# A change to a kernel

A Trainium2 kernel in Tile. Each change is traced through the code before it is run; then its result is given, and at the end why.

## The inputs

From the reference program:

~~~python
D_MODEL = 1024
BATCH = 1
SEQ = 512
DEPTH = 1
MEM_LEN = 256
POOL_WINDOWS = (2, 4, 8, 16)
POOL_GROUPS = 4
POOL_GROUP_DIM = D_MODEL // 8
POOL_DIM = POOL_GROUPS * POOL_GROUP_DIM
MLA_HEADS = 8
QK_NOPE_DIM = 128
QK_ROPE_DIM = 64
V_HEAD_DIM = 128
Q_LORA_RANK = 384
KV_LORA_RANK = 256
MLA_V_DIM = MLA_HEADS * V_HEAD_DIM
ROPE_THETA = 10000.0
Q_BLOCK = 128
XATTN_HEADS = 4
XATTN_HEAD_DIM = 128
XATTN_DIM = XATTN_HEADS * XATTN_HEAD_DIM
N_BRANCHES = 3
IN_SPLIT_SIZES = (POOL_DIM, Q_LORA_RANK, KV_LORA_RANK, QK_ROPE_DIM, XATTN_DIM, N_BRANCHES * D_MODEL)
D_IN = sum(IN_SPLIT_SIZES)
N_GROUPS = 4
EXPERTS_PER_GROUP = 8
N_EXPERTS = N_GROUPS * EXPERTS_PER_GROUP
TOP_K = 2
D_EXPERT = D_MODEL // 4
MOE_BLOCK = 128
RMS_EPS = 1e-6
NEG_INF = -1e30
kernel_name = "hybrid_pool_mla_memxattn_hmoe"
~~~

The reference program's inputs, by name, type and shape:

~~~text
x: float32 [1, 512, 1024]
mem: float32 [1, 256, 1024]
positions: int32 [1, 512]
mix_norm_g: float32 [1, 1024]
w_in: float32 [1, 1024, 4800]
gate_b: float32 [1, 3, 1024]
q_norm_g: float32 [1, 384]
w_uq: float32 [1, 384, 1536]
kv_norm_g: float32 [1, 256]
w_uk: float32 [1, 256, 1024]
w_uv: float32 [1, 256, 1024]
pool_w: float32 [1, 4, 128, 128]
pool_scale: float32 [1, 512]
mem_norm_g: float32 [1, 1024]
w_mem_kv: float32 [1, 1024, 1024]
w_br_pool: float32 [1, 512, 1024]
w_br_mla: float32 [1, 1024, 1024]
w_br_mem: float32 [1, 512, 1024]
w_out: float32 [1, 1024, 1024]
ffn_norm_g: float32 [1, 1024]
w_router_group: float32 [1, 1024, 4]
b_router_group: float32 [1, 4]
w_router_expert: float32 [1, 1024, 32]
b_router_expert: float32 [1, 32]
w_gate_e: float32 [1, 32, 1024, 256]
w_up_e: float32 [1, 32, 1024, 256]
w_down_e: float32 [1, 32, 256, 1024]
final_norm_g: float32 [1024]
~~~

## The kernel

This version passes the check below.

~~~python
from contextlib import ExitStack
import numpy as np
import concourse.bass as bass
import concourse.tile as tile
from concourse import mybir
from concourse._compat import with_exitstack
F32 = mybir.dt.float32
F32R = mybir.dt.float32r
BF16 = mybir.dt.bfloat16
I32 = mybir.dt.int32
AF = mybir.ActivationFunctionType
OP = mybir.AluOpType
AX = mybir.AxisListType.X
PSUM = bass.MemoryType.PSUM
DRAM = bass.MemoryType.DRAM
T = 512
D = 1024
MEM = 256
KD = 8
HEADS = 8
XHEADS = 4
WINDOWS = (2, 4, 8, 16)
NG = 4
EPG = 8
NE = 32
DE = 256
CAP = 64
EPS = 1e-6
NEG = -1e30
C_IDENT, C_ONES, C_IOTA1, C_TOKS, C_IO4, C_IO32 = 0, 128, 256, 320, 448, 452
C_TOKID, C_TILE, C_INVF, C_SGN, C_CNT, C_END = 484, 488, 492, 493, 494, 558
B_IDENT, B_ONES, B_MASK, B_TRI = 0, 128, 256, 384
P_MIX, P_MEM, P_Q, P_KV, P_PS, P_GB, P_FFN, P_END = 0, 8, 16, 19, 21, 25, 49, 57
@with_exitstack
def trunk_and_moe(ctx, tc, a, out):
    nc = tc.nc
    v, s, g, pe = nc.vector, nc.scalar, nc.gpsimd, nc.tensor
    def pool(name, **kw):
        return tc.tile_pool(name=name, bufs=1, reuse_waits="tile", **kw)
    opened = []
    class Scope:
        def __init__(self, name, **kw):
            self.cm = pool(name, **kw)
            self.p = self.cm.__enter__()
            opened.append(self)
        def close(self):
            self.cm.__exit__(None, None, None)
            opened.remove(self)
    cst = Scope("cst").p
    U = Scope("u").p
    G2s = Scope("g2")
    G2 = G2s.p
    G1s = Scope("g1", side="right")
    G1 = G1s.p
    dram = Scope("dram", space=DRAM).p
    PAs = Scope("pa", space=PSUM)
    PA = PAs.p
    n = [0]
    def nm(b):
        n[0] += 1
        return f"{b}{n[0]}"
    def ut(dt=F32, shape=(128, 512)):
        return U.tile(list(shape), dt, tag="u", name=nm("u"), bufs=25)
    def gt(dt=F32, shape=(128, 512)):
        return G1.tile(list(shape), dt, tag="g", name=nm("g"), bufs=36)
    def mt(dt=F32, shape=(128, 512)):
        return G2.tile(list(shape), dt, tag="m", name=nm("m"), bufs=6)
    def rt(dt=F32, shape=(128, 1024)):
        return U.tile(list(shape), dt, tag="r", name=nm("r"), bufs=3)
    def bank(p, tag, bufs, shape=(128, 512)):
        return p.tile(list(shape), F32, tag=tag, name=nm(tag), bufs=bufs)
    def mmb():
        return bank(PA, "mm", 4)
    K = cst.tile([128, C_END], F32, name="K")
    PR = cst.tile([128, P_END], F32, name="PR")
    KB = cst.tile([128, 512], BF16, name="KB")
    ident = K[:, C_IDENT:C_IDENT + 128]
    ones = K[:, C_ONES:C_ONES + 128]
    eps = cst.tile([128, 1], F32, name="eps")
    wr = cst.tile([128, KD, 36], F32, name="wr")
    brb = cst.tile([128, 36], F32, name="brb")
    sync = nc.sync
    def sub_lo(lo, x, hi, eng):
        eng.tensor_tensor(lo, x, hi.bitcast(F32), op=OP.subtract)
    def split(hi, lo, x, eng=None, scale=None):
        if scale is None:
            s.copy(hi, x)
            sub_lo(lo, x, hi, eng or v)
        else:
            s.activation(hi, x, AF.Copy, scale=scale)
            v.scalar_tensor_tensor(lo, x, scale, hi.bitcast(F32), op0=OP.mult, op1=OP.subtract)
    def rsqrt(dst, ms, inv):
        s.activation(dst, ms, AF.Sqrt, bias=eps[:, 0:1], scale=inv)
        v.reciprocal(dst, dst)
    chunks = [("w_in", c, 1024) for c in range(6)]
    chunks += [("w_in", c, 1024) for c in range(6, 10)]
    chunks += [("w_mk", c, 1024) for c in range(4)] + [("w_mv", c, 1024) for c in range(4)]
    chunks += [("w_in", c, 1024) for c in range(10, 14)]
    chunks += [("w_in", 14 + b * 8 + d, 1024) for b in (1, 0, 2) for d in range(KD)]
    chunks += [("w_bpm", d, 1024) for d in range(KD)]
    chunks += [("w_r_", 0, 384), ("w_v", 0, 512), ("w_qk", 0, 640)]
    for h in range(HEADS):
        if h + 1 < HEADS:
            chunks.append(("w_qk", h + 1, 640))
        if h < 6:
            chunks.append(("w_v", (h + 1) // 2, 512) if h % 2 else ("w_r_", h // 2 + 1, 384))
    chunks += [("w_bl", d, 1024) for d in range(KD)] + [("w_o", d, 1024) for d in range(KD)]
    LD = 3
    class Stream:
        raw, done, at = {}, {}, 0
        nload = nsplit = 0
        def load(self, upto):
            while self.nload < min(upto, len(chunks)):
                name, i, cols = chunks[self.nload]
                r = rt()
                sync.dma_start(r[:, :cols], a[name][i])
                self.raw[self.nload] = r
                self.nload += 1
        def split(self, upto):
            while self.nsplit < min(upto, len(chunks)):
                c = self.nsplit
                self.load(c + 1)
                cols = chunks[c][2]
                r = self.raw.pop(c)
                hi = G2.tile([128, 1024], F32R, tag="wh", name=nm("wh"), bufs=3)
                lo = G2.tile([128, 1024], F32R, tag="wl", name=nm("wl"), bufs=3)
                s.copy(hi[:, :cols], r[:, :cols])
                name = chunks[c][0]
                on_v = name in ("w_bl", "w_o") or c < 2 or (name in ("w_mk", "w_mv") and c % 2)
                sub_lo(lo[:, :cols], r[:, :cols], hi[:, :cols], v if on_v else g)
                self.done[c] = (hi, lo)
                self.nsplit += 1
        def use(self, name, i, ahead=2):
            c = self.at
            assert chunks[c][:2] == (name, i), (chunks[c], name, i)
            self.at += 1
            self.split(c + 1 + ahead)
            self.load(self.nsplit + LD)
            return self.done.pop(c)
    WS = Stream()
    def mm3(ps, terms, start=True, stop=True):
        m = len(terms)
        for i, (lh, ll, rh, rl) in enumerate(terms):
            pe.matmul(ps, lhsT=lh, rhs=rh, start=start and i == 0, stop=False)
            pe.matmul(ps, lhsT=lh, rhs=rl, start=False, stop=False)
        for i, (lh, ll, rh, rl) in enumerate(terms):
            pe.matmul(ps, lhsT=ll, rhs=rh, start=False, stop=stop and i == m - 1)
    def kterms(w, rhs, n=KD, base=0):
        return [(w[0][:, (base + k) * 128:(base + k + 1) * 128], w[1][:, (base + k) * 128:(base + k + 1) * 128], rhs[k][0], rhs[k][1])
                for k in range(n)]
    late = []
    def defer(n, f):
        late.append([n, f])
    def tick():
        for e in late:
            e[0] -= 1
        for e in [e for e in late if e[0] <= 0]:
            late.remove(e)
            e[1]()
    order = tc.manual_schedule()
    order.__enter__()
    sync.dma_start(PR, a["params"])
    g.memset(eps, EPS)
    xs, acc, acc2 = [], None, None
    sqs = []
    for k in range(KD):
        xr = mt()
        sync.dma_start(xr, a["xT"][:, k])
        if k == 0:
            WS.load(1)
        if k == 4:
            WS.load(2)
        h, l = ut(F32R), ut(F32R)
        gk = PR[:, P_MIX + k:P_MIX + k + 1]
        split(h, l, xr, scale=gk)
        if k == 0:
            WS.split(1)
        xs.append((h, l))
        sq = gt()
        if k % 2:
            s.activation(sq, xr, AF.Square)
            if acc is None:
                acc = sq
            else:
                v.tensor_tensor(acc, acc, sq, op=OP.add)
        else:
            g.tensor_tensor(sq, xr, xr, op=OP.mult)
            if acc2 is None:
                acc2 = sq
            else:
                sqs.append(sq)
    sync.dma_start(K, a["consts"])
    for sq in sqs:
        v.tensor_tensor(acc2, acc2, sq, op=OP.add)
    v.tensor_tensor(acc, acc, acc2, op=OP.add)
    rx = gt()
    def unit(name, i, rhs):
        w = WS.use(name, i)
        ps = mmb()
        mm3(ps, kterms(w, rhs))
        tick()
        return ps
    def inproj(c):
        return unit("w_in", c, xs)
    def scaled(ps, alloc, eng=None):
        z = alloc()
        v.tensor_tensor(z, ps, rx, op=OP.mult)
        return z
    def squared(z):
        q = gt()
        s.activation(q, z, AF.Square)
        return q
    def latent_norm(sq):
        ps = mmb()
        for i, q in enumerate(sq):
            pe.matmul(ps, lhsT=ones, rhs=q, start=i == 0, stop=i == len(sq) - 1)
        r = gt()
        rsqrt(r, ps, 1.0 / (128 * len(sq)))
        return r
    def latent_end(zs, r, gcol, res):
        for i, z in enumerate(zs):
            v.scalar_tensor_tensor(z, z, PR[:, gcol + i:gcol + i + 1], r, op0=OP.mult, op1=OP.mult)
            h, l = gt(F32R), gt(F32R)
            split(h, l, z, g)
            res.append((h, l))
    ms = []
    macc = [None]
    def mem_prep(k2):
        mr = mrs[k2]
        h, l = ut(F32R, (128, 2, MEM)), ut(F32R, (128, 2, MEM))
        for j in range(2):
            split(h[:, j], l[:, j], mr[:, j], scale=PR[:, P_MEM + 2 * k2 + j:P_MEM + 2 * k2 + j + 1])
            ms.append((h[:, j], l[:, j]))
        sq = gt()
        s.activation(sq, mr.rearrange("p a b -> p (a b)"), AF.Square)
        if macc[0] is None:
            macc[0] = sq
        else:
            g.tensor_tensor(macc[0], macc[0], sq, op=OP.add)
    mrs = []
    for k2 in range(4):
        mrs.append(gt(F32, (128, 2, MEM)))
    p0 = inproj(0)
    for k2 in range(4):
        sync.dma_start(mrs[k2], a["memT"][:, 2 * k2:2 * k2 + 2])
    pwr = gt()
    sync.dma_start(pwr, a["pool_w"])
    p1 = inproj(1)
    ps = mmb()
    pe.matmul(ps, lhsT=ones, rhs=acc, start=True, stop=True)
    rsqrt(rx, ps, 1.0 / D)
    sync.dma_start(wr, a["w_r"])
    sync.dma_start(brb, a["b_r"].broadcast_to([128, 36]))
    kb, pos, ang = gt(), gt(I32), gt()
    sync.dma_start(kb, a["consts_b"])
    sync.dma_start(pos, a["positions"].broadcast_to([128, T]))
    s.copy(KB, kb)
    v.tensor_copy(ang, pos)
    v.tensor_scalar(ang, ang, K[:, C_INVF:C_INVF + 1], None, op0=OP.mult)
    ckv, cq = [], []
    p2 = inproj(2)
    zk = [scaled(p0, gt), scaled(p1, gt)]
    sk = [squared(z) for z in zk]
    p3 = inproj(3)
    mem_prep(0)
    zq = [scaled(p2, gt)]
    sq_ = [squared(zq[0])]
    p4 = inproj(4)
    mem_prep(1)
    zq.append(scaled(p3, gt))
    sq_.append(squared(zq[1]))
    rk = latent_norm(sk)
    p5 = inproj(5)
    zq.append(scaled(p4, gt))
    sq_.append(squared(zq[2]))
    latent_end(zk, rk, P_KV, ckv)
    yp = [None] * 4
    pw = gt(F32R), gt(F32R)
    split(*pw, pwr, g)
    kr = None
    rm = gt()
    rmp = cst.tile([128, 2], F32, name="rmp")
    for gi, w in enumerate(WINDOWS):
        pu = inproj(6 + gi)
        if gi == 0:
            kr = scaled(p5, gt)
            rq = latent_norm(sq_)
            mem_prep(2)
        if gi == 1:
            mem_prep(3)
        u = scaled(pu, mt)
        if gi == 3:
            st = mmb()
            pe.matmul(st[:, :MEM], lhsT=ones, rhs=macc[0][:, :MEM], start=True, stop=True)
            s.activation(rm[:, :MEM], st[:, :MEM], AF.Sqrt, bias=eps[:, 0:1], scale=1.0 / D)
            st = mmb()
            for j in range(2):
                pe.matmul(st[:, j:j + 1], lhsT=macc[0][:, j * 128:(j + 1) * 128], rhs=ones[:, 0:1], start=True, stop=True)
            rsqrt(rmp, st[:, 0:2], 1.0 / D)
            v.reciprocal(rm[:, :MEM], rm[:, :MEM])
        cur = u
        d = 1
        while d < w:
            nx = mt()
            v.tensor_tensor(nx[:, d:], cur[:, d:], cur[:, :T - d], op=OP.add)
            v.tensor_copy(nx[:, :d], cur[:, :d])
            cur = nx
            d *= 2
        e = w - 1
        v.tensor_tensor(cur[:, :e], cur[:, :e], K[:, C_CNT + 16 * gi:C_CNT + 16 * gi + e], op=OP.mult)
        v.scalar_tensor_tensor(cur, cur, 1.0 / w, u, op0=OP.mult, op1=OP.subtract)
        h, l = mt(F32R), mt(F32R)
        split(h, l, cur, g)
        def mix(gi=gi, h=h, l=l):
            ps = mmb()
            sl = slice(gi * 128, (gi + 1) * 128)
            mm3(ps, [(pw[0][:, sl], pw[1][:, sl], h, l)])
            yh, yl = gt(F32R), gt(F32R)
            split(yh, yl, ps, scale=PR[:, P_PS + gi:P_PS + gi + 1])
            yp[gi] = (yh, yl)
        defer(2, mix)
        if gi == 1:
            latent_end(zq, rq, P_Q, cq)
        if gi == 2:
            g.tensor_tensor(macc[0][:, :MEM], macc[0][:, :MEM], macc[0][:, MEM:], op=OP.add)
    km = []
    for h_ in range(XHEADS):
        w = WS.use("w_mk", h_)
        ps = mmb()
        mm3(ps[:, :MEM], kterms(w, ms))
        tick()
        t = mt()
        v.tensor_tensor(t[:, :MEM], ps[:, :MEM], rm[:, :MEM], op=OP.mult)
        kk = gt(F32R)
        split(kk[:, :MEM], kk[:, MEM:], t[:, :MEM])
        km.append(kk)
    vps = [mmb(), mmb()]
    for c in range(4):
        w = WS.use("w_mv", c)
        for j in range(2):
            js = slice(j * 128, (j + 1) * 128)
            mm3(vps[j], [(ms[2 * c + i][0][:, js], ms[2 * c + i][1][:, js], w[0][:, i * 512:(i + 1) * 512], w[1][:, i * 512:(i + 1) * 512])
                         for i in range(2)], start=c == 0, stop=c == 3)
    vm = []
    for j in range(2):
        h, l = gt(F32R), gt(F32R)
        split(h, l, vps[j], scale=rmp[:, j:j + 1])
        vm.append((h, l))
    xq = []
    for h_ in range(XHEADS):
        z = scaled(inproj(10 + h_), mt)
        h, l = ut(F32R), ut(F32R)
        split(h, l, z, scale=128.0 ** -0.5)
        xq.append((h, l))
    def softmax(S, w):
        st4 = cst.tile([128, 4], F32, tag="st4", name=nm("st4"), bufs=6)
        v.reduce_max(st4[:, 0:1], S[:, :w], axis=AX, negate=True)
        P = mt()
        s.activation(P[:, :w], S[:, :w], AF.Exp, bias=st4[:, 0:1], accum_out=st4[:, 1:2])
        def finish():
            v.reciprocal(st4[:, 2:3], st4[:, 1:2])
            v.tensor_scalar(P[:, :w], P[:, :w], st4[:, 2:3], None, op0=OP.mult)
        return P, finish
    def ptile():
        return G2.tile([128, 1664], F32R, tag="pt", name=nm("pt"), bufs=2)
    G1big = cst.tile([128, KD, T], F32, tag="acc", name="g1big", bufs=1)
    gates = [[None] * KD for _ in range(3)]
    gext = []
    def gate_alloc(b, d):
        if b == 1:
            return G1big[:, d]
        if b == 0 or d == 0:
            return ut()
        if d <= 5:
            return gt()
        if not gext:
            gext.append(ptile())
        return gext[0][:, (d - 6) * 512:(d - 5) * 512].bitcast(F32)
    sig = []
    def gate_units():
        for b in (1, 0, 2):
            for d in range(KD):
                w = WS.use("w_in", 14 + b * 8 + d)
                ps = mmb()
                tm = kterms(w, xs)
                for k, (lh, ll, rh, rl) in enumerate(tm):
                    pe.matmul(ps, lhsT=lh, rhs=rh, start=k == 0, stop=False)
                    pe.matmul(ps, lhsT=lh, rhs=rl, start=False, stop=False)
                    if k == 5:
                        yield
                for k, (lh, ll, rh, rl) in enumerate(tm):
                    pe.matmul(ps, lhsT=ll, rhs=rh, start=False, stop=k == KD - 1)
                t = gate_alloc(b, d)
                v.tensor_tensor(t, ps, rx, op=OP.mult)
                gates[b][d] = t
                c = P_GB + b * 8 + d
                f = (lambda t=t, c=c: s.activation(t, t, AF.Sigmoid, bias=PR[:, c:c + 1]))
                if sig is not None and mem_busy[0]:
                    sig.append(f)
                else:
                    f()
                yield
    mem_busy = [True]
    GU = gate_units()
    def fill():
        next(GU, None)
        tick()
    ym = []
    for h_ in range(XHEADS):
        qh, ql = xq[h_]
        ph, pl = ptile(), ptile()
        Ps = []
        for i in range(4):
            S = bank(PA, "s", 2)
            qs = slice(i * 128, (i + 1) * 128)
            mm3(S[:, :MEM], [(qh[:, qs], ql[:, qs], km[h_][:, :MEM], km[h_][:, MEM:])])
            P, fin = softmax(S, MEM)
            Ps.append(P)
            defer(1, fin)
            if i % 2:
                fill()
        for i in range(4):
            qs = slice(i * 128, (i + 1) * 128)
            tp = bank(PA, "tp", 2, (128, 4, 128))
            for j in range(2):
                pe.transpose(tp[:, j], Ps[i][:, j * 128:(j + 1) * 128], ident)
            dh = ph[:, :1024].rearrange("p (j q) -> p j q", j=2)[:, :, qs]
            dl = pl[:, :1024].rearrange("p (j q) -> p j q", j=2)[:, :, qs]
            split(dh, dl, tp[:, 0:2])
            if i % 2:
                fill()
        ps = mmb()
        hs = slice(h_ * 128, (h_ + 1) * 128)
        mm3(ps, [(vm[j][0][:, hs], vm[j][1][:, hs], ph[:, j * T:(j + 1) * T], pl[:, j * T:(j + 1) * T]) for j in range(2)])
        h, l = gt(F32R), gt(F32R)
        split(h, l, ps)
        ym.append((h, l))
        fill()
    sgn = K[:, C_SGN:C_SGN + 1]
    TWO_PI = 2.0 * np.pi
    c1 = 6.28125
    c2 = 2029.0 / 2 ** 20
    c3 = float(TWO_PI - c1 - c2)
    MAGIC = 12582912.0
    PI_LO = 3.1415925
    def table(quarter):
        t, m = gt(), mt()
        v.tensor_scalar(m, ang, 1.0 / TWO_PI, 0.25 * quarter, op0=OP.mult, op1=OP.add)
        v.tensor_scalar(m, m, MAGIC, -MAGIC, op0=OP.add, op1=OP.add)
        v.scalar_tensor_tensor(t, m, -c1, ang, op0=OP.mult, op1=OP.add)
        v.scalar_tensor_tensor(t, m, -c2, t, op0=OP.mult, op1=OP.add)
        v.scalar_tensor_tensor(t, m, -c3, t, op0=OP.mult, op1=OP.add)
        v.tensor_scalar(t, t, float(np.pi / 2) * quarter, PI_LO, op0=OP.add, op1=OP.min)
        v.tensor_scalar(t, t, -PI_LO, None, op0=OP.max)
        return t
    def swap(src):
        b = mt()
        for q in range(4):
            o = (q ^ 1) * 32
            s.copy(b[q * 32:(q + 1) * 32], src[o:o + 32])
        return b
    cos = table(1)
    fill()
    sin = table(0)
    fill()
    s.activation(cos, cos, AF.Sin)
    s.activation(sin, sin, AF.Sin)
    v.tensor_scalar(sin, sin, sgn, None, op0=OP.mult)
    b = swap(kr)
    v.tensor_tensor(kr, kr, cos, op=OP.mult)
    v.tensor_tensor(b, b, sin, op=OP.mult)
    v.tensor_tensor(kr, kr, b, op=OP.add)
    K2, kl = gt(F32R), gt(F32R)
    split(K2, kl, kr)
    mem_busy[0] = False
    for f in sig:
        f()
    for _ in GU:
        tick()
    part = gates[0]
    for d in range(KD):
        w = WS.use("w_bpm", d)
        res = []
        for j, y in enumerate((yp, ym)):
            ps = mmb()
            mm3(ps, kterms(w, y, 4, 4 * j))
            res.append(ps)
        v.tensor_tensor(part[d], res[0], part[d], op=OP.mult)
        v.tensor_tensor(gates[2][d], res[1], gates[2][d], op=OP.mult)
        g.tensor_tensor(part[d], part[d], gates[2][d], op=OP.add)
        gates[2][d] = None
    scale = 192.0 ** -0.5
    Q2, V, QK, PT, yb = {}, {}, {}, {}, [None] * HEADS
    def proj_r(p):
        w = WS.use("w_r_", p)
        ps = mmb()
        mm3(ps, kterms(w, cq, 3))
        x, b = mt(), swap(ps)
        v.tensor_tensor(x, ps, cos, op=OP.mult)
        g.tensor_tensor(b, b, sin, op=OP.mult)
        g.tensor_tensor(x, x, b, op=OP.add)
        Q2[p] = [gt(F32R), gt(F32R)]
        def rest():
            A, B = Q2[p]
            s.activation(A[0:64], x[0:64], AF.Copy, scale=scale)
            s.activation(B[64:128], x[64:128], AF.Copy, scale=scale)
            v.scalar_tensor_tensor(A[64:128], x[0:64], scale, A[0:64].bitcast(F32), op0=OP.mult, op1=OP.subtract)
            v.scalar_tensor_tensor(B[0:64], x[64:128], scale, B[64:128].bitcast(F32), op0=OP.mult, op1=OP.subtract)
        defer(3, rest)
    def proj_v(p, half, w):
        if half == 0:
            V[p] = []
        ps = mmb().rearrange("p (a b) -> p a b", a=2)
        for i in range(2):
            ts_ = slice((2 * half + i) * 128, (2 * half + i + 1) * 128)
            mm3(ps[:, i], [(ckv[k][0][:, ts_], ckv[k][1][:, ts_], w[0][:, k * 256:(k + 1) * 256], w[1][:, k * 256:(k + 1) * 256])
                           for k in range(2)])
        h, l = ut(F32R, (128, 2, 256)), ut(F32R, (128, 2, 256))
        split(h, l, ps)
        V[p] += [(h[:, 0], l[:, 0]), (h[:, 1], l[:, 1])]
    def proj_q(h_):
        w = WS.use("w_qk", h_)
        ps = mmb()
        mm3(ps, kterms(w, cq, 3))
        qh, ql = ut(F32R), ut(F32R)
        split(qh, ql, ps, scale=scale)
        QK[h_] = [qh, ql, w]
    def proj_k(h_):
        w = QK[h_].pop()
        ps = mmb()
        mm3(ps, kterms(w, ckv, 2, 3))
        kh, kl_ = ut(F32R), ut(F32R)
        split(kh, kl_, ps)
        QK[h_] += [kh, kl_]
    def scores(h_, i):
        qh, ql, kh, kl_ = QK[h_]
        A = Q2[h_ // 2][h_ % 2]
        rb = slice((h_ % 2) * 64, (h_ % 2) * 64 + 64)
        w = (i + 1) * 128
        qs = slice(i * 128, w)
        S = bank(PA, "s", 2)
        mm3(S[:, :w], [(qh[:, qs], ql[:, qs], kh[:, :w], kl_[:, :w])], stop=False)
        pe.matmul(S[:, :w], lhsT=A[:, qs], rhs=K2[:, :w], start=False, stop=False)
        pe.matmul(S[:, :w], lhsT=A[rb, qs], rhs=kl[rb, :w], start=False, stop=False)
        pe.matmul(S[:, i * 128:w], lhsT=KB[:, 0:128], rhs=KB[:, B_MASK:B_MASK + 128], start=False, stop=True)
        P, fin = softmax(S, w)
        PT[h_, i] = P
        defer(1, fin)
    def trans(h_, i):
        P = PT.pop((h_, i))
        if i == 3:
            PT[h_] = (ptile(), ptile())
        ph, pl = PT[h_]
        tp = bank(PA, "tp", 2, (128, 4, 128))
        for j in range(i + 1):
            pe.transpose(tp[:, j], P[:, j * 128:(j + 1) * 128], ident)
        split(score_blocks(ph, i), score_blocks(pl, i), tp[:, :i + 1])
    def mix_v(h_):
        ph, pl = PT.pop(h_)
        vv = V[h_ // 2]
        ps = mmb()
        hs = slice((h_ % 2) * 128, (h_ % 2) * 128 + 128)
        for j in range(4):
            o, wd_ = 512 * j, T - j * 128
            mm3(ps[:, j * 128:], [(vv[j][0][:, hs], vv[j][1][:, hs], ph[:, o:o + wd_], pl[:, o:o + wd_])], start=j == 0, stop=j == 3)
        h, l = gt(F32R), gt(F32R)
        split(h, l, ps)
        yb[h_] = (h, l)
    proj_r(0)
    tick()
    w = WS.use("w_v", 0)
    proj_v(0, 0, w)
    tick()
    proj_v(0, 1, w)
    tick()
    proj_q(0)
    tick()
    proj_k(0)
    tick()
    bl = {}
    def lat(d, ks, stop=False):
        if d not in bl:
            bl[d] = (WS.use("w_bl", d, max(2 - d, 0) if d < 3 else 2), mmb())
        w, ps = bl[d]
        tm = [(w[0][:, k * 128:(k + 1) * 128], w[1][:, k * 128:(k + 1) * 128], yb[k][0], yb[k][1]) for k in ks]
        mm3(ps, tm, start=ks[0] == 0, stop=stop)
    for h_ in range(HEADS):
        last = h_ == HEADS - 1
        scores(h_, 3)
        tick()
        if h_:
            trans(h_ - 1, 0)
        if last:
            lat(0, [0, 1, 2, 3])
        else:
            proj_q(h_ + 1)
        tick()
        if h_:
            mix_v(h_ - 1)
            tick()
        scores(h_, 2)
        tick()
        if last:
            lat(0, [4, 5])
        else:
            proj_k(h_ + 1)
        tick()
        trans(h_, 3)
        scores(h_, 1)
        tick()
        if last:
            lat(0, [6])
            lat(1, [0, 1])
        elif h_ < 6:
            p = h_ // 2 + 1
            if h_ % 2:
                w = WS.use("w_v", p)
                proj_v(p, 0, w)
            else:
                proj_r(p)
        tick()
        trans(h_, 2)
        scores(h_, 0)
        tick()
        if last:
            lat(1, [2, 3, 4])
        elif h_ < 6 and h_ % 2:
            proj_v(p, 1, w)
        tick()
        trans(h_, 1)
    tick()
    lat(1, [5, 6])
    trans(7, 0)
    lat(2, [0, 1, 2])
    mix_v(7)
    lat(2, [3, 4, 5, 6])
    merged = []
    mx = []
    def merge(d):
        ps = bl[d][1]
        t = mt()
        v.tensor_tensor(t, ps, G1big[:, d], op=OP.mult)
        v.tensor_tensor(t, t, part[d], op=OP.add)
        if d < 4:
            h, l = ut(F32R), ut(F32R)
        elif d == 4:
            h, l = ut(F32R), mt(F32R)
        else:
            if not mx:
                mx.extend([ptile(), ptile()])
            h, l = (e[:, (d - 5) * 512:(d - 4) * 512] for e in mx)
        split(h, l, t, v if d == KD - 1 else g)
        merged.append((h, l))
    for d in range(3):
        lat(d, [7], stop=True)
        if d == 0:
            WS.split(WS.at + 1)
        merge(d)
    for d in range(3, KD):
        lat(d, list(range(KD)), stop=True)
        merge(d)
    G1s.close()
    W1 = Scope("w1", side="right").p
    W = {}
    def load_expert(e):
        p, q, b = (W1, "a", 3) if e % 5 < 3 else (W2, "b", 2)
        gu = p.tile([128, KD, 2 * DE], F32, tag="gu" + q, name=nm("gu"), bufs=b)
        wd = p.tile([128, 2, D], F32, tag="wd" + q, name=nm("wd"), bufs=b)
        sync.dma_start(gu, a["w_e"][e, :, 0:4096].rearrange("p (k f) -> p k f", k=KD))
        sync.dma_start(wd, a["w_e"][e, :, 4096:6144].rearrange("p (k f) -> p k f", k=2))
        W[e] = (gu, wd)
    X2 = []
    ssum = None
    def o_unit(d, ks):
        if d not in bl:
            bl[d] = (WS.use("w_o", d), (mmb() if d < 2 else bank(PB, "mm", 2)))
        w, ps = bl[d]
        tm = kterms(w, merged)
        if ks == 0:
            for k in range(5):
                pe.matmul(ps, lhsT=tm[k][0], rhs=tm[k][2], start=k == 0, stop=False)
                pe.matmul(ps, lhsT=tm[k][0], rhs=tm[k][3], start=False, stop=False)
        else:
            for k in range(5, KD):
                pe.matmul(ps, lhsT=tm[k][0], rhs=tm[k][2], start=False, stop=False)
                pe.matmul(ps, lhsT=tm[k][0], rhs=tm[k][3], start=False, stop=False)
            for k in range(KD):
                pe.matmul(ps, lhsT=tm[k][1], rhs=tm[k][2], start=False, stop=k == KD - 1)
    def o_post(d, xr, xg):
        for t in range(4):
            pe.matmul(lgs[t][:, 0:36], lhsT=xg[:, t * 128:(t + 1) * 128], rhs=wr[:, d], start=d == 0, stop=d == KD - 1)
        tp = bank(PB, "tr", 2, (128, 4, 128))
        for t in range(4):
            pe.transpose(tp[:, t], xg[:, t * 128:(t + 1) * 128], ident)
        h, l = ut(F32R, (128, 4, 128)), ut(F32R, (128, 4, 128))
        split(h, l, tp)
        X2.append((h, l))
        tp = bank(PB, "tr", 2, (128, 4, 128))
        for t in range(4):
            pe.transpose(tp[:, t], xr[:, t * 128:(t + 1) * 128], ident)
        s.copy(ACC[:, :, d], tp)
    bl.clear()
    ACC = cst.tile([128, 4, KD, 128], F32, tag="acc", name="ACC", bufs=1)
    PAs.close()
    PBs = Scope("pb", space=PSUM)
    PB = PBs.p
    mmb = lambda: bank(PB, "mm", 2)
    lgs = [bank(PB, "lg", 4, (128, 64)) for _ in range(4)]
    pend = None
    for d in range(KD):
        xr = mt()
        sync.dma_start(xr, a["xT"][:, d])
        o_unit(d, 0)
        if pend:
            o_post(*pend)
        o_unit(d, 1)
        v.tensor_tensor(xr, bl[d][1], xr, op=OP.add)
        xg = mt()
        s.activation(xg, xr, AF.Copy, scale=PR[:, P_FFN + d:P_FFN + d + 1])
        sq = mt()
        if d == KD - 1:
            s.activation(sq, xr, AF.Square)
        else:
            g.tensor_tensor(sq, xr, xr, op=OP.mult)
        if ssum is None:
            ssum = sq
        else:
            (v if d == KD - 1 else g).tensor_tensor(ssum, ssum, sq, op=OP.add)
        pend = (d, xr, xg)
        if 1 <= d <= 3:
            load_expert(d - 1)
    o_post(*pend)
    st = mmb()
    for t in range(4):
        pe.matmul(st[:, t:t + 1], lhsT=ssum[:, t * 128:(t + 1) * 128], rhs=ones[:, 0:1], start=True, stop=True)
    G2s.close()
    W2 = Scope("w2").p
    load_expert(3)
    load_expert(4)
    r2 = cst.tile([128, 4], F32, name="r2")
    rsqrt(r2, st[:, 0:4], 1.0 / D)
    R1 = ut(F32, (128, 4, 128))
    L = R1[:, :, 0:36]
    for t in range(4):
        v.scalar_tensor_tensor(L[:, t], lgs[t][:, 0:36], r2[:, t:t + 1], brb, op0=OP.mult, op1=OP.add)
    sm = cst.tile([128, 16, 4], F32, name="sm")
    def bc(x, *shape):
        while len(x.shape) < len(shape):
            x = x.unsqueeze(len(x.shape))
        return x.broadcast_to(list(shape))
    def row(c, w):
        return K[:, c:c + w].unsqueeze(1).broadcast_to([128, 4, w])
    def first_max(dst, x, tmp, mx, ix, c, w):
        v.tensor_reduce(mx, x, axis=AX, op=OP.max)
        v.tensor_tensor(tmp, x, bc(mx, 128, 4, w), op=OP.is_equal)
        v.scalar_tensor_tensor(tmp, tmp, -100.0, row(c, w), op0=OP.mult, op1=OP.add)
        v.tensor_reduce(ix, tmp, axis=AX, op=OP.min)
        v.tensor_tensor(dst, tmp, bc(ix, 128, 4, w), op=OP.is_equal)
    R2 = ut(F32, (128, 4, 128))
    Lg = L[:, :, 0:4]
    og = R2[:, :, 0:4]
    tg = R2[:, :, 4:8]
    first_max(og, Lg, tg, sm[:, 0], sm[:, 1], C_IO4, 4)
    pen = R2[:, :, 8:12]
    v.tensor_scalar(pen, og, -1.0, 1e30, op0=OP.add, op1=OP.mult)
    Le = R2[:, :, 32:64]
    v.tensor_tensor(Le.rearrange("p t (a b) -> p t a b", a=4), L[:, :, 4:36].rearrange("p t (a b) -> p t a b", a=4),
                    pen.unsqueeze(3).broadcast_to([128, 4, 4, 8]), op=OP.add)
    A1 = R2[:, :, 64:96]
    A2 = R2[:, :, 96:128]
    t32 = R1[:, :, 64:96]
    first_max(A1, Le, t32, sm[:, 2], sm[:, 3], C_IO32, 32)
    v.scalar_tensor_tensor(Le, A1, NEG, Le, op0=OP.mult, op1=OP.add)
    first_max(A2, Le, t32, sm[:, 4], sm[:, 5], C_IO32, 32)
    Ab = ut(BF16, (128, 4, 32))
    v.tensor_tensor(Ab, A1, A2, op=OP.add)
    cps = bank(PB, "mm", 2, (128, 4, 32))
    for t in range(4):
        for j in range(t):
            pe.matmul(cps[:, t], lhsT=KB[:, B_ONES:B_ONES + 128], rhs=Ab[:, j], start=j == 0, stop=False)
        pe.matmul(cps[:, t], lhsT=KB[:, B_TRI:B_TRI + 128], rhs=Ab[:, t], start=t == 0, stop=True)
    code = cst.tile([128, 4, NE], F32, name="code")
    v.scalar_tensor_tensor(code, cps, 1.0, Ab, op0=OP.add, op1=OP.mult)
    t4 = R1[:, :, 36:40]
    v.tensor_tensor(t4, Lg, bc(sm[:, 0], 128, 4, 4), op=OP.subtract)
    s.activation(t4, t4, AF.Exp)
    v.tensor_reduce(sm[:, 6], t4, axis=AX, op=OP.add)
    v.tensor_tensor(sm[:, 7], sm[:, 4], sm[:, 2], op=OP.subtract)
    s.activation(sm[:, 8], sm[:, 7], AF.Exp)
    v.scalar_tensor_tensor(sm[:, 9], sm[:, 8], 1.0, sm[:, 6], op0=OP.add, op1=OP.mult)
    v.reciprocal(sm[:, 10], sm[:, 9])
    v.tensor_tensor(sm[:, 11], sm[:, 10], sm[:, 8], op=OP.mult)
    Wd = R1[:, :, 96:128]
    v.tensor_tensor(t32, A1, bc(sm[:, 10], 128, 4, 32), op=OP.mult)
    v.tensor_tensor(Wd, A2, bc(sm[:, 11], 128, 4, 32), op=OP.mult)
    v.tensor_tensor(Wd, Wd, t32, op=OP.add)
    tok = K[:, C_TOKID:C_TOKID + 4]
    INF = cst.tile([128, 4, NE // 2, 8], F32R, name="INF")
    def pairs(x):
        return x.rearrange("p t (a b) -> p t a b", b=2)
    v.tensor_copy(INF[:, :, :, 0:2], pairs(Wd))
    v.tensor_tensor(INF[:, :, :, 2:4], pairs(Wd), INF[:, :, :, 0:2].bitcast(F32), op=OP.subtract)
    v.tensor_copy(INF[:, :, :, 4], bc(r2, 128, 4, 16))
    v.tensor_tensor(INF[:, :, :, 5], bc(r2, 128, 4, 16), INF[:, :, :, 4].bitcast(F32), op=OP.subtract)
    v.tensor_copy(INF[:, :, :, 6], bc(tok, 128, 4, 16))
    v.tensor_copy(INF[:, :, :, 7], bc(tok, 128, 4, 16))
    mps = bank(PB, "mm", 2, (128, 32))
    for t in range(4):
        pe.matmul(mps, lhsT=KB[:, B_ONES:B_ONES + 128], rhs=Ab[:, t], start=t == 0, stop=t == 3)
    v.reduce_max(sm[:, 13, 0:1], mps, axis=AX)
    flag = cst.tile([128, 1], I32, name="flag")
    v.tensor_scalar(flag, sm[:, 13, 0:1], float(CAP), None, op0=OP.is_gt)
    PBs.close()
    PC = Scope("pc", space=PSUM).p
    iota = K[:, C_IOTA1:C_IOTA1 + CAP].unsqueeze(1).unsqueeze(1)
    toks = K[:, C_TOKS:C_TOKS + 128].unsqueeze(1).broadcast_to([128, 4, 128])
    HALF = (slice(0, CAP), slice(CAP, 2 * CAP))
    class Group:
        def __init__(self, cd, npair):
            self.cd, self.w, self.xe = cd, npair * 128, []
            self.per = 512 // self.w
        def onehot(self):
            self.P = rt(F32R, (128, 4, self.w))
            ne = self.w // CAP
            v.tensor_tensor(self.P.rearrange("p t (a b) -> p t a b", b=CAP), iota.broadcast_to([128, 4, ne, CAP]),
                            self.cd.unsqueeze(3).broadcast_to([128, 4, ne, CAP]), op=OP.is_equal)
        def gather(self, k):
            j = k % self.per
            if j == 0:
                self.ps = bank(PC, "xe", 2, (128, self.per, self.w))
            h, l = X2[k]
            for t in range(4):
                pe.matmul(self.ps[:, j], lhsT=h[:, t], rhs=self.P[:, t], start=t == 0, stop=False)
                pe.matmul(self.ps[:, j], lhsT=l[:, t], rhs=self.P[:, t], start=False, stop=t == 3)
            if j == self.per - 1:
                x = ut(F32, (128, self.per, self.w))
                s.copy(x, self.ps)
                self.xe.append(x)
    class Pair:
        def __init__(self, grp, i, inf, wts=None):
            self.grp, self.o, self.inf, self.wts = grp, i * 128, inf, wts
        def info(self):
            ips = bank(PC, "cb", 2, (128, 8))
            for t in range(4):
                pe.matmul(ips, lhsT=self.grp.P[:, t, self.o:self.o + 128], rhs=self.inf[:, t], start=t == 0, stop=t == 3)
            it = cst.tile([128, 12], F32, tag="it", name=nm("it"), bufs=4)
            v.tensor_copy(it[:, 0:8], ips)
            v.tensor_tensor(it[:, 8:9], it[:, 4:5], it[:, 5:6], op=OP.add)
            for b, r in enumerate(HALF):
                v.tensor_tensor(it[r, 9:10], it[r, b:b + 1], it[r, b + 2:b + 3], op=OP.add)
            self.it, self.rs, self.wt = it, it[:, 8:9], it[:, 9:10]
        def where(self):
            tk = cst.tile([128, 4], F32, tag="tk", name=nm("tk"), bufs=2)
            v.tensor_scalar(tk, K[:, C_TILE:C_TILE + 4], self.it[:, 6:7], -1.0, op0=OP.subtract, op1=OP.mult)
            self.PT = ut(F32R, (128, 4, 128))
            v.tensor_tensor(self.PT, toks, tk.unsqueeze(2).broadcast_to([128, 4, 128]), op=OP.is_equal)
        def x(self, k, r):
            g_ = self.grp
            return g_.xe[k // g_.per][:, k % g_.per, self.o + r.start:self.o + r.stop]
        def up(self):
            gu = bank(PC, "gu", 1)
            for k in range(KD):
                for b, r in enumerate(HALF):
                    pe.matmul(gu[r], lhsT=self.x(k, r), rhs=self.wts[b][0][:, k], start=k == 0, stop=k == KD - 1)
            self.a = ut()
            s.activation(self.a[:, 0:256], gu[:, 0:256], AF.Silu, scale=self.rs)
            v.scalar_tensor_tensor(self.a[:, 0:256], gu[:, 256:512], self.rs, self.a[:, 0:256], op0=OP.mult, op1=OP.mult)
        def turn(self):
            tp = bank(PC, "at", 1, (128, 2, 128))
            for j in range(2):
                pe.transpose(tp[:, j], self.a[:, j * 128:(j + 1) * 128], ident)
            self.aT = self.a[:, 256:512].rearrange("p (a b) -> p a b", a=2)
            s.copy(self.aT, tp)
        def down(self):
            ys = []
            for hf in range(2):
                y = bank(PC, "y", 2)
                for k in range(2):
                    for b, r in enumerate(HALF):
                        pe.matmul(y[r], lhsT=self.aT[:, k, r], rhs=self.wts[b][1][:, k, hf * 512:(hf + 1) * 512], start=k == 0, stop=k == 1)
                ys.append(y)
            wt = self.wt
            self.y = rt(F32R), rt(F32R)
            for hf in range(2):
                hs = slice(hf * 512, (hf + 1) * 512)
                s.activation(self.y[0][:, hs], ys[hf], AF.Copy, scale=wt)
                v.scalar_tensor_tensor(self.y[1][:, hs], ys[hf], wt, self.y[0][:, hs].bitcast(F32), op0=OP.mult, op1=OP.subtract)
        def combine(self, i):
            t, hs = i // 2, slice((i % 2) * 512, (i % 2) * 512 + 512)
            cb = bank(PC, "cb", 2)
            pe.matmul(cb, lhsT=self.PT[:, t], rhs=self.y[0][:, hs], start=True, stop=False)
            pe.matmul(cb, lhsT=self.PT[:, t], rhs=self.y[1][:, hs], start=False, stop=True)
            dst = ACC[:, t].rearrange("p a b -> p (a b)")[:, hs]
            v.tensor_tensor(dst, dst, cb, op=OP.add)
    NP = NE // 2
    GP = [Group(code[:, :, 4 * q:4 * q + 4], 2) for q in range(NP // 2)]
    PP = [Pair(GP[p // 2], p % 2, INF[:, :, p]) for p in range(NP)]
    GP[0].onehot()
    for k in range(KD):
        GP[0].gather(k)
        if k == 1:
            PP[0].info()
            PP[1].info()
    PP[0].where()
    for p, q in enumerate(PP):
        q.wts = [W.pop(2 * p), W.pop(2 * p + 1)]
        ng = GP[p // 2 + 1] if p < NP - 2 else None
        if ng and p % 2 == 0:
            ng.onehot()
        q.up()
        for i in range(4):
            if p:
                PP[p - 1].combine(2 * i)
                PP[p - 1].combine(2 * i + 1)
            if ng:
                ng.gather(4 * (p % 2) + i)
            if i == 1:
                q.turn()
                if p + 1 < NP:
                    PP[p + 1].where()
        if ng and p % 2 == 0:
            PP[p + 2].info()
            PP[p + 3].info()
        q.down()
        for e in (2 * p + 5, 2 * p + 6):
            if e < NE:
                load_expert(e)
    for i in range(8):
        PP[-1].combine(i)
    order.__exit__(None, None, None)
    with tc.If(nc.values_load(flag[0:1, 0:1], min_val=0, max_val=1) > 0):
        cdd = dram.tile([NP, 128, 4, 2], F32, name="cdd")
        ind = dram.tile([NP, 128, 4, 8], F32, name="ind")
        for t in range(4):
            nc.sync.dma_start(cdd[:, :, t].rearrange("a p b -> p a b"), pairs(code)[:, t])
            nc.sync.dma_start(ind[:, :, t].rearrange("a p b -> p a b"), INF[:, t].bitcast(F32))
        with tc.For_i(0, NP, 1) as p:
            cd = ut(F32, (128, 4, 2))
            nc.sync.dma_start(cd, cdd[bass.ds(p, 1)].rearrange("a p t b -> p (a t) b"))
            fr = ut(F32, (128, 4, 8))
            nc.sync.dma_start(fr, ind[bass.ds(p, 1)].rearrange("a p t b -> p (a t) b"))
            inf = ut(F32R, (128, 4, 8))
            v.tensor_copy(inf, fr)
            wts = []
            for b in range(2):
                gu = W1.tile([128, KD, 2 * DE], F32, tag="gua", name=nm("gu"), bufs=3)
                wd = W1.tile([128, 2, D], F32, tag="wda", name=nm("wd"), bufs=3)
                src = a["w_e"].rearrange("(q two) p f -> q two p f", two=2)[bass.ds(p, 1), b].rearrange("a p f -> p (a f)")
                nc.sync.dma_start(gu, src[:, 0:4096].rearrange("p (k f) -> p k f", k=KD))
                nc.sync.dma_start(wd, src[:, 4096:6144].rearrange("p (k f) -> p k f", k=2))
                wts.append((gu, wd))
            with tc.For_i(1, T // CAP, 1):
                v.tensor_scalar(cd, cd, -float(CAP), None, op0=OP.add)
                gq = Group(cd, 1)
                q = Pair(gq, 0, inf, wts)
                gq.onehot()
                q.info()
                q.where()
                for k in range(KD):
                    gq.gather(k)
                q.up()
                q.turn()
                q.down()
                for i in range(8):
                    q.combine(i)
    gf = rt()
    nc.sync.dma_start(gf, a["final_g"].broadcast_to([128, D]))
    fs = cst.tile([128, 8], F32, name="fs")
    for t in range(4):
        x = ACC[:, t].rearrange("p a b -> p (a b)")
        junk = rt()
        s.activation(junk, x, AF.Square, accum_out=fs[:, 2 * t:2 * t + 1])
        rsqrt(fs[:, 2 * t + 1:2 * t + 2], fs[:, 2 * t:2 * t + 1], 1.0 / D)
        v.scalar_tensor_tensor(x, x, fs[:, 2 * t + 1:2 * t + 2], gf, op0=OP.mult, op1=OP.mult)
        nc.sync.dma_start(out[0, t * 128:(t + 1) * 128], x)
    while opened:
        opened[-1].close()
def score_blocks(t, i):
    b = t[:, 128 * i:128 * i + 128]
    return bass.AP(tensor=b.tensor, offset=b.offset, ap=[list(b.ap[0]), [384, i + 1], [1, 128]])
def layout(i):
    f = lambda x: np.ascontiguousarray(x)
    c = np.zeros((128, C_END), np.float32)
    ar = np.arange(128)
    c[:, C_IDENT:C_IDENT + 128] = np.eye(128)
    c[:, C_ONES:C_ONES + 128] = 1.0
    b = np.concatenate([np.eye(128), np.ones((128, 128)), np.where(ar[None, :] > ar[:, None], NEG, 0.0),
                        ar[:, None] < ar[None, :]], axis=1).astype(np.float32)
    c[:, C_IOTA1:C_IOTA1 + CAP] = np.arange(1, CAP + 1)
    c[:, C_TOKS:C_TOKS + 128] = np.arange(128)
    c[:, C_TILE:C_TILE + 4] = 128 * np.arange(4)
    c[:, C_IO4:C_IO4 + 4] = np.arange(4)
    c[:, C_IO32:C_IO32 + 32] = np.arange(32)
    c[:, C_TOKID:C_TOKID + 4] = ar[:, None] + 128 * np.arange(4)
    half = np.arange(0, 64, 2, dtype=np.float32) / np.float32(64)
    invf = np.float32(1.0) / (np.float32(10000.0) ** half).astype(np.float32)
    c[:, C_INVF] = np.tile(invf, 4)
    c[:, C_SGN] = np.tile(np.repeat(np.array([-1.0, 1.0]), 32), 2)
    for gi, w in enumerate(WINDOWS):
        c[:, C_CNT + 16 * gi:C_CNT + 16 * (gi + 1)] = np.float32(w) / np.minimum(np.arange(16) + 1, w).astype(np.float32)
    def cols(x, m):
        return x.reshape(m, 128).T
    p = np.concatenate([cols(i["mix_norm_g"], 8), cols(i["mem_norm_g"], 8), cols(i["q_norm_g"], 3), cols(i["kv_norm_g"], 2),
                        cols(i["pool_scale"], 4), cols(i["gate_b"], 24), cols(i["ffn_norm_g"], 8)], axis=1)
    def ktile(w):
        return w.reshape(-1, 128, w.shape[1]).transpose(1, 0, 2)
    def mtiles(w, m):
        k = w.shape[0] // 128
        return f(w.reshape(k, 128, m, 128).transpose(2, 1, 0, 3).reshape(m, 128, k * 128))
    w = i["w_in"][0]
    rope = w[:, 1152:1216]
    order = np.concatenate([w[:, 896:1152], w[:, 512:896], rope, rope, w[:, 0:512], w[:, 1216:]], axis=1)
    wq = i["w_uq"][0].reshape(3, 128, 4, 2, 192)
    wqn = wq[..., :128].transpose(2, 3, 1, 0, 4).reshape(HEADS, 128, 384)
    wuk = i["w_uk"][0].reshape(2, 128, HEADS, 128).transpose(2, 1, 0, 3).reshape(HEADS, 128, 256)
    wuv = i["w_uv"][0].reshape(2, 128, 4, 256).transpose(2, 1, 0, 3).reshape(4, 128, 512)
    wmk = i["w_mem_kv"][0]
    gu = np.concatenate([i["w_gate_e"][0].reshape(NE, KD, 128, DE), i["w_up_e"][0].reshape(NE, KD, 128, DE)], axis=3)
    gu = gu.transpose(0, 2, 1, 3).reshape(NE, 128, 4096)
    wd = i["w_down_e"][0].reshape(NE, 2, 128, D).transpose(0, 2, 1, 3).reshape(NE, 128, 2048)
    return {
        "consts": c,
        "consts_b": f(b),
        "params": f(p),
        "xT": f(i["x"][0].T.reshape(KD, 128, T).transpose(1, 0, 2)),
        "memT": f(i["mem"][0].T.reshape(KD, 128, MEM).transpose(1, 0, 2)),
        "positions": f(i["positions"].reshape(1, T)),
        "w_in": mtiles(order, 38),
        "pool_w": f(i["pool_w"][0].transpose(1, 0, 2).reshape(128, 512)),
        "w_mk": mtiles(wmk[:, :512], 4),
        "w_mv": f(wmk[:, 512:].reshape(4, 2, 128, 512).transpose(0, 2, 1, 3).reshape(4, 128, 1024)),
        "w_qk": f(np.concatenate([wqn, wuk], axis=2)),
        "w_r_": f(wq[..., 128:].transpose(2, 1, 0, 3, 4).reshape(4, 128, 384)),
        "w_v": f(wuv),
        "w_bpm": f(np.concatenate([mtiles(i["w_br_pool"][0], 8), mtiles(i["w_br_mem"][0], 8)], axis=2)),
        "w_bl": mtiles(i["w_br_mla"][0], 8),
        "w_o": mtiles(i["w_out"][0], 8),
        "w_r": f(np.concatenate([ktile(i["w_router_group"][0]), ktile(i["w_router_expert"][0])], axis=2)),
        "b_r": f(np.concatenate([i["b_router_group"][0], i["b_router_expert"][0]]).reshape(1, 36)),
        "w_e": f(np.concatenate([gu, wd], axis=2)),
        "final_g": f(i["final_norm_g"].reshape(1, D)),
    }
def kernel(**inputs):
    import concourse.bacc as bacc
    from concourse.bass_utils import run_bass_kernel_spmd
    arrays = layout({k: np.asarray(x) for k, x in inputs.items()})
    nc = bacc.Bacc("TRN2", target_bir_lowering=False, num_devices=1)
    aps = {k: nc.dram_tensor(f"in_{k}", x.shape, mybir.dt.from_np(x.dtype), kind="ExternalInput").ap() for k, x in arrays.items()}
    out = nc.dram_tensor("out_0_dram", (1, T, D), F32, kind="ExternalOutput").ap()
    with tile.TileContext(nc) as tc:
        trunk_and_moe(tc, aps, out)
    r = run_bass_kernel_spmd(nc, [{f"in_{k}": x for k, x in arrays.items()}], core_ids=[0])
    return r.results[0]["out_0_dram"]
~~~

## The check

Each version is built for the chip and then run in the instruction-level simulator with its race detector on. The run must end, and the outputs must be finite and agree with the reference within bounds. A version can fail by a data race, a semaphore race, a deadlock, NaN or inf, wrong values, a read of memory that it has not written, or a refusal by the build. The simulator fills memory that was never written with NaN and refuses most reads of bytes that still belong to an earlier tile. Tile gives a tile its slot at its first write; tiles of one tag take their slots in the order in which the code first writes them, while other ready work may be reordered; a deadlock over slots is found when the kernel is built. The race detector takes semaphore waits and drains, with what follows from them, as order. Queue order serves between TensorE's matmuls and transposes, except in the row-tile case below; on another engine it does not order a compute instruction's write after an earlier compute instruction's read, whatever the distance. It also counts as data races, when nothing orders them, two engines on one PSUM bank and 32-partition quadrant, reads included; two matmuls from different row tiles of one tiling mode into one bank and quadrant; and two Pool instructions in which different Q7 cores both read or both write the same 16 partitions, the cores being counted from each operand's start partition. A wait on an engine's compute instruction covers its earlier compute instructions. Most reads of SBUF or PSUM bytes last written under another tensor's name are refused, padding included.

## Change 1, to the kernel above

~~~diff
--- before.py
+++ after.py
@@ -807,9 +807,11 @@
     mps = bank(PB, "mm", 2, (128, 32))
     for t in range(4):
         pe.matmul(mps, lhsT=KB[:, B_ONES:B_ONES + 128], rhs=Ab[:, t], start=t == 0, stop=t == 3)
-    v.reduce_max(sm[:, 13, 0:1], mps, axis=AX)
+    nt = cst.tile([128, NE // 2 + 2], F32, name="nt")
     flag = cst.tile([128, 1], I32, name="flag")
-    v.tensor_scalar(flag, sm[:, 13, 0:1], float(CAP), None, op0=OP.is_gt)
+    v.reduce_max(nt[:, 0:16], mps.rearrange("p (a b) -> p a b", b=2), axis=AX)
+    v.reduce_max(nt[:, 16:17], nt[:, 0:16], axis=AX)
+    v.tensor_scalar(flag, nt[:, 16:17], float(CAP), None, op0=OP.is_gt)
     PBs.close()
     PC = Scope("pc", space=PSUM).p
     iota = K[:, C_IOTA1:C_IOTA1 + CAP].unsqueeze(1).unsqueeze(1)
@@ -902,12 +904,62 @@
             PP[0].info()
             PP[1].info()
     PP[0].where()
+    def overflow():
+        cdd = dram.tile([NP, 128, 4, 2], F32, name="cdd")
+        ind = dram.tile([NP, 128, 4, 8], F32, name="ind")
+        ntd = dram.tile([128, NP], F32, name="ntd")
+        for t in range(4):
+            sync.dma_start(cdd[:, :, t].rearrange("a p b -> p a b"), pairs(code)[:, t])
+            sync.dma_start(ind[:, :, t].rearrange("a p b -> p a b"), INF[:, t].bitcast(F32))
+        sync.dma_start(ntd, nt[:, 0:16])
+        with tc.For_i(0, NP, 1) as p:
+            ct = cst.tile([128, 2], F32, name="ct")
+            sync.dma_start(ct[:, 0:1], ntd[:, bass.ds(p, 1)])
+            more = cst.tile([128, 1], I32, name="more")
+            v.tensor_scalar(more, ct[:, 0:1], float(CAP), None, op0=OP.is_gt)
+            with tc.If(nc.values_load(more[0:1, 0:1], min_val=0, max_val=1) > 0):
+                cd = cst.tile([128, 4, 2], F32, name="cd")
+                fr = cst.tile([128, 4, 8], F32, name="fr")
+                inf = cst.tile([128, 4, 8], F32R, name="inf")
+                sync.dma_start(cd, cdd[bass.ds(p, 1)].rearrange("a p t b -> p (a t) b"))
+                sync.dma_start(fr, ind[bass.ds(p, 1)].rearrange("a p t b -> p (a t) b"))
+                v.tensor_copy(inf, fr)
+                wts = []
+                for b in range(2):
+                    gu = W2.tile([128, KD, 2 * DE], F32, tag="gub", name=nm("gu"), bufs=2)
+                    wd = W2.tile([128, 2, D], F32, tag="wdb", name=nm("wd"), bufs=2)
+                    src = a["w_e"].rearrange("(q two) p f -> q two p f", two=2)[bass.ds(p, 1), b].rearrange("a p f -> p (a f)")
+                    sync.dma_start(gu, src[:, 0:4096].rearrange("p (k f) -> p k f", k=KD))
+                    sync.dma_start(wd, src[:, 4096:6144].rearrange("p (k f) -> p k f", k=2))
+                    wts.append((gu, wd))
+                left = cst.tile([128, 8], F32, name="left")
+                v.tensor_scalar(left[:, 0:7], K[:, C_IOTA1:C_IOTA1 + 7], float(CAP), ct[:, 0:1], op0=OP.mult, op1=OP.is_lt)
+                v.reduce_sum(left[:, 7:8], left[:, 0:7], axis=AX)
+                last = cst.tile([128, 1], I32, name="last")
+                v.tensor_scalar(last, left[:, 7:8], 1.0, None, op0=OP.add)
+                with tc.For_i(1, nc.values_load(last[0:1, 0:1], min_val=2, max_val=8), 1):
+                    v.tensor_scalar(cd, cd, -float(CAP), None, op0=OP.add)
+                    gq = Group(cd, 1)
+                    q = Pair(gq, 0, inf, wts)
+                    gq.onehot()
+                    for k in range(KD):
+                        gq.gather(k)
+                    q.info()
+                    q.where()
+                    q.up()
+                    q.turn()
+                    q.down()
+                    for i in range(8):
+                        q.combine(i)
     for p, q in enumerate(PP):
         q.wts = [W.pop(2 * p), W.pop(2 * p + 1)]
         ng = GP[p // 2 + 1] if p < NP - 2 else None
         if ng and p % 2 == 0:
             ng.onehot()
         q.up()
+        if p == NP - 1:
+            gf = W1.tile([128, D], F32, tag="gua", name="gf", bufs=3)
+            sync.dma_start(gf, a["final_g"].broadcast_to([128, D]))
         for i in range(4):
             if p:
                 PP[p - 1].combine(2 * i)
@@ -921,58 +973,27 @@
         if ng and p % 2 == 0:
             PP[p + 2].info()
             PP[p + 3].info()
+        if p == NP - 1:
+            order.__exit__(None, None, None)
+            with tc.If(nc.values_load(flag[0:1, 0:1], min_val=0, max_val=1) > 0):
+                overflow()
+            order = tc.manual_schedule()
+            order.__enter__()
         q.down()
         for e in (2 * p + 5, 2 * p + 6):
             if e < NE:
                 load_expert(e)
-    for i in range(8):
-        PP[-1].combine(i)
-    order.__exit__(None, None, None)
-    with tc.If(nc.values_load(flag[0:1, 0:1], min_val=0, max_val=1) > 0):
-        cdd = dram.tile([NP, 128, 4, 2], F32, name="cdd")
-        ind = dram.tile([NP, 128, 4, 8], F32, name="ind")
-        for t in range(4):
-            nc.sync.dma_start(cdd[:, :, t].rearrange("a p b -> p a b"), pairs(code)[:, t])
-            nc.sync.dma_start(ind[:, :, t].rearrange("a p b -> p a b"), INF[:, t].bitcast(F32))
-        with tc.For_i(0, NP, 1) as p:
-            cd = ut(F32, (128, 4, 2))
-            nc.sync.dma_start(cd, cdd[bass.ds(p, 1)].rearrange("a p t b -> p (a t) b"))
-            fr = ut(F32, (128, 4, 8))
-            nc.sync.dma_start(fr, ind[bass.ds(p, 1)].rearrange("a p t b -> p (a t) b"))
-            inf = ut(F32R, (128, 4, 8))
-            v.tensor_copy(inf, fr)
-            wts = []
-            for b in range(2):
-                gu = W1.tile([128, KD, 2 * DE], F32, tag="gua", name=nm("gu"), bufs=3)
-                wd = W1.tile([128, 2, D], F32, tag="wda", name=nm("wd"), bufs=3)
-                src = a["w_e"].rearrange("(q two) p f -> q two p f", two=2)[bass.ds(p, 1), b].rearrange("a p f -> p (a f)")
-                nc.sync.dma_start(gu, src[:, 0:4096].rearrange("p (k f) -> p k f", k=KD))
-                nc.sync.dma_start(wd, src[:, 4096:6144].rearrange("p (k f) -> p k f", k=2))
-                wts.append((gu, wd))
-            with tc.For_i(1, T // CAP, 1):
-                v.tensor_scalar(cd, cd, -float(CAP), None, op0=OP.add)
-                gq = Group(cd, 1)
-                q = Pair(gq, 0, inf, wts)
-                gq.onehot()
-                q.info()
-                q.where()
-                for k in range(KD):
-                    gq.gather(k)
-                q.up()
-                q.turn()
-                q.down()
-                for i in range(8):
-                    q.combine(i)
-    gf = rt()
-    nc.sync.dma_start(gf, a["final_g"].broadcast_to([128, D]))
     fs = cst.tile([128, 8], F32, name="fs")
     for t in range(4):
+        PP[-1].combine(2 * t)
+        PP[-1].combine(2 * t + 1)
         x = ACC[:, t].rearrange("p a b -> p (a b)")
         junk = rt()
         s.activation(junk, x, AF.Square, accum_out=fs[:, 2 * t:2 * t + 1])
         rsqrt(fs[:, 2 * t + 1:2 * t + 2], fs[:, 2 * t:2 * t + 1], 1.0 / D)
         v.scalar_tensor_tensor(x, x, fs[:, 2 * t + 1:2 * t + 2], gf, op0=OP.mult, op1=OP.mult)
-        nc.sync.dma_start(out[0, t * 128:(t + 1) * 128], x)
+        sync.dma_start(out[0, t * 128:(t + 1) * 128], x)
+    order.__exit__(None, None, None)
     while opened:
         opened[-1].close()
 def score_blocks(t, i):
~~~

### Trace

1. The hunks in order.
 - Router tail: `sm[:, 13, 0:1]` gives way to a new cst tile `nt` [128, 18]. It holds 16 pair maxima and the overall maximum, and feeds `flag`.
 - `overflow()`: DRAM tiles cdd, ind, ntd; cst tiles ct, more, cd, fr, inf, left, last; weights in W2 tags gub/wdb; an `If` inside `For_i`; an inner `For_i` with a runtime end.
 - Pair loop at p = 15: `gf` is allocated in W1 tag gua after `q.up()`.
 - Pair loop at p = 15: the manual schedule is closed, the overflow `If` runs, and a new schedule opens before `q.down()`.
 - Tail: the last pair's combines are interleaved with the final norm inside the second schedule; `gf` no longer comes from rt.

2. `nt`. `mps.rearrange("p (a b) -> p a b", b=2)` is [128, 16, 2], and the X reduce gives [128, 16], which matches `nt[:, 0:16]`. The source is one PSUM tensor read by VectorE, which is legal, and the output is fp32 in SBUF. The second reduce reads columns 0 to 15, already written, and writes column 16. `flag` reads column 16. Column 17 is never written; the only later reader is `sync.dma_start(ntd, nt[:, 0:16])`, which does not touch it. `mps` is last read before `PBs.close()`, as before.

3. Does SBUF still fit? The peak is the trunk, when cst, u, g2 and g1 are open together. In bytes per partition, padded to 32:
 - u is 25·2048 + 3·4096 = 63488.
 - g2 is 6·2048 + 6·4096 + 2·6656 = 50176.
 - g1 is 36·2048 = 73728.
 - Old cst: K 2240, PR 256, KB 1024, eps 32, wr 1152, brb 160, rmp 32, st4 192, acc 16384, r2 32, sm 256, code 512, INF 2048, flag 32, it 256, tk 64, fs 32, in all 24704.
 - The old total is 212096.
 - New cst: nt 96, ct 32, more 32, cd 32, fr 128, inf 128, left 32, last 32, in all 512.
 - The new total is 212608.
 
 The Trainium skill, on SBUF size, gives 224 less 16 KiB, so about 208 KiB. That leaves about 200 bytes. Tight, but it fits by this sum. The later phase holds W1 (73728) and W2 (49152) in place of g1 and g2, which is smaller or equal.

4. `gf` in tag gua, 3 slots. Class "a" is `e % 5 < 3`. The last tenants are 25, 26, 27, then 30 (loaded at the end of p = 12) and 31 (end of p = 13). Expert 30 takes the slot of 25, read by `PP[12].up`; 31 takes that of 26, read by `PP[13].up`; `gf` takes that of 27, also last read by `PP[13].up`. All those reads precede in code, so no cycle arises. The DMA writes all 1024 columns and the tail reads just those.

5. Tiles alive across the `If` at p = 15. `PP[14].combine(0..7)` has been issued in the i loop, so both of its rt tiles can be released, and `GP[7].P` was last read by its info and gather. All three rt slots are therefore available. In u, the live tiles are 16 of X2, `PP[15].PT` and `PP[15].a`, 18 of 25. Overflow adds, per trip, two xe tiles (w = 128, per = 4), one PT and one a, 22 in all. Tag it has 4 slots with only PP[15]'s held; tk has 2 and its contents are consumed in `where`.

6. PSUM in overflow. Tags are xe 2, cb 2, gu 1, at 1, y 2, eight banks as before. Before the `If`, `PP[15]` has had its gu consumed by the activation and the `scalar_tensor_tensor`, and its at copied by `s.copy(self.aT, tp)`. No bank is held over the block. Could overflow damage `aT`? It lives in `a`, a u tile whose release follows `down`, so its slot is not offered.

7. Weights in W2. Class "b" experts 28 and 29 were the last users; `PP[14].up` and `PP[14].down` read them and are earlier. Both gub and wdb slots are free, while wda for 30 and 31 stays held in W1 for `q.down()`. Moving overflow's weights to W2 is what keeps it from wanting gua slots held by `gf`, 30 and 31.

8. Overflow arithmetic. `left[:, 0:7]` is (1..7)·64 < count. Count 65 gives 1, so last = 2 and one trip. Count 200 gives 64, 128 and 192, so last = 4 and three trips, covering ranks 65 to 256. Count 512 gives 64 to 448, so last = 8 and seven trips. The bounds 2 and 8 hold, because the branch is entered only above 64. `ct[:, 0:1]` is loaded before both of its readers; column 1 is unread. The pointer scalar is [128, 1] fp32 in SBUF, beside an immediate, which VectorE accepts.

9. Loaded data. cdd, ind and ntd are fully written before the loop and read under the same names. `cd`, `fr` and `inf` are written at every taken branch before use. Skipped pairs have count ≤ 64, where the old code's one-hots would be empty, so the result is unchanged. Gather now precedes info in the inner loop; both only read `P`.

10. The second schedule and tail. `down` takes two rt slots for y, held until `PP[-1].combine(7)`. `junk` for t = 0 takes the third slot; t = 1 reuses it once the earlier activation ends, and that activation does not depend on a later combine. So the rt chain advances. Combines 2t and 2t+1 cover both 512-column halves of `ACC[:, t]` (`t = i // 2`), so each norm sees complete rows; later combines touch other t. Overflow's additions come earlier on the same ACC tile, tracked by Tile.

11. Names. `p` and `q` in `overflow` are local to it; `order` is rebound and closed again after the tail. An `If` nested in a `For_i`, and a loop end from `values_load`, are new nestings; their lowering is not printed, and the Trainium skill does not forbid them.

12. Nothing was found to break. The riskiest new access is `q.down()` reading `aT` and wda after the branch; `self.aT = self.a[:, 256:512]` stays held, and overflow's W2 tags close it. The remaining doubts are the margin of about 200 bytes and the nested control flow. The forecast is that the version passes.

Verdict before the run: it passes the check (chance of passing: 75 in 100).

### Result

The version passed the check.

## Why change 1 passed

A near version deadlocked:

~~~text
DeadlockException: Deadlock detected!
Tile r1350_6746 (needed by I-6656, BassTileConditionalBlock from kernel.py::957) is waiting for a slot of tag 'r' of pool 'u' (bufs=3); only 2 of that tag's slots are held (by r1344_6635, r1345_6636), but this control-flow block can't start until as many are free as its body uses.
If the tiles on a line above must be live at the same time, raise bufs= for their tag or give some of them another tag.
  line 1071, in kernel: with tile.TileContext(nc) as tc:
~~~

From that version to this one:

~~~diff
--- before.py
+++ after.py
@@ -953,10 +953,4 @@
                         q.combine(i)
     for p, q in enumerate(PP):
-        if p == NP - 1:
-            order.__exit__(None, None, None)
-            with tc.If(nc.values_load(flag[0:1, 0:1], min_val=0, max_val=1) > 0):
-                overflow()
-            order = tc.manual_schedule()
-            order.__enter__()
         q.wts = [W.pop(2 * p), W.pop(2 * p + 1)]
         ng = GP[p // 2 + 1] if p < NP - 2 else None
@@ -980,4 +974,10 @@
             PP[p + 2].info()
             PP[p + 3].info()
+        if p == NP - 1:
+            order.__exit__(None, None, None)
+            with tc.If(nc.values_load(flag[0:1, 0:1], min_val=0, max_val=1) > 0):
+                overflow()
+            order = tc.manual_schedule()
+            order.__enter__()
         q.down()
         for e in (2 * p + 5, 2 * p + 6):
~~~

The easiest place to break is tag `r` of pool `u`, which has `bufs=3`. One trip of `overflow()` can need all three: `onehot` takes one for `self.P`, and `down` takes two with `self.y = rt(F32R), rt(F32R)`.

The rule comes from the message: a control-flow block "can't start until as many are free as its body uses". The body takes three `r` tiles, so the safe place for the `If` is where no `r` tile is held; the message itself shows only that one free slot is too few.

In this version the `If` follows the `i` loop, whose last trip issues `PP[p - 1].combine(2 * i + 1)` and so finishes the reads of `PP[14].y`. It also precedes `q.down()`, which would give `PP[15]` its own two `y` tiles. `GP[7].P` was last read by infos and gathers in the trips p = 12 and 13. All three slots can be free.

The near version put the `If` at the top of the p = 15 trip. There the message reports two slots held, by r1344_6635 and r1345_6636. These are `PP[14].y`: between r1345 and r1350, the body's `self.P`, the counter in `nm` names only the four weight tiles of `overflow()`, so the two held tiles are the pair that `PP[14].down` took last, and its combines come only after the block. The block I-6656 waits for them, and they wait for combines behind the block. The two moved hunks are the whole difference.

On a chip. No chip run of this version is shown, and a pass in the simulator leaves that open.

The trace in hindsight. Step 5 decided it: `PP[14].combine(0..7)` is issued before the block, so "All three rt slots are therefore available." It never counted that the body takes up to three, one for `P` and two for `y`; for the body it listed only the `u` tiles and the tags `it` and `tk`. Step 12 then named `aT` and wda as the riskiest access, not tag `r`.

Step 7 is false in "gua slots held by `gf`, 30 and 31". The gua tiles of 30 and 31 are last read by `q.up()`, before the block, so only `gf` holds one of three there. The tag short of slots would be wda, with two of three held for `q.down()`.

The pass settles that the margin of about 200 bytes and the nested control flow build. It does not show whether the overflow branch ran.

To carry over. When a control-flow block moves within code that shares its pool tags, count the slots its body uses per tag and check that the last reads of enough tiles of that tag come before the block, not behind it.
